# A change to a kernel

A Trainium2 kernel in raw Bass. Each change is traced through the code before it is run; then its result is given, and at the end why.

## The inputs

From the reference program:

~~~python
D_MODEL = 1024
BATCH = 1
SEQ = 512
DEPTH = 1
DEC_BATCH = 8
DEC_SEQ = 4
PAST_LEN = 2048
PAGE_SIZE = 128
ATT_HEADS = 8
ATT_KV_HEADS = 2
ATT_HEAD_DIM = 64
ATT_GROUP = ATT_HEADS // ATT_KV_HEADS
WINDOW = 128
ROPE_THETA = 10000.0
DN_HEADS = 4
DN_HEAD_DIM = 128
CONV_WIDTH = 4
DN_CHUNK = 64
MEM_LEN = 256
X_HEADS = 4
X_HEAD_DIM = D_MODEL // X_HEADS
N_KEYS = 128
N_EXPERTS = N_KEYS * N_KEYS
PEER_HEADS = 8
PEER_QDIM = 256
PEER_TOPK = 16
PEER_BLOCK = 128
LN_EPS = 1e-5
RMS_EPS = 1e-6
NEG_INF = -1e30
DEEPNORM_ALPHA = (2 * DEPTH) ** 0.25
DEEPNORM_BETA = (8 * DEPTH) ** -0.25
ATT_Q = ATT_HEADS * ATT_HEAD_DIM
ATT_KV = ATT_KV_HEADS * ATT_HEAD_DIM
DN_W = DN_HEADS * DN_HEAD_DIM
MIX_WIDTH = ATT_Q + DN_W
CONV_CH = 3 * DN_W
IN_SIZES = (ATT_Q, ATT_KV, ATT_KV, CONV_CH, DN_HEADS, DN_HEADS, DN_W)
IN_SPLITS = tuple(int(s) for s in np.cumsum(IN_SIZES)[:-1])
kernel_name = 'hymba_swa_gdn_peer_step'
~~~

The reference program's inputs, by name, type and shape:

~~~text
x_prompt: float32 [1, 512, 1024]
x_sample: float32 [8, 4, 1024]
cache_swa_k: float32 [1, 8, 128, 2, 64]
cache_swa_v: float32 [1, 8, 128, 2, 64]
state_dn: float32 [1, 8, 4, 128, 128]
state_dn_conv: float32 [1, 8, 3, 1536]
cache_mem_k: float32 [1, 8, 256, 4, 256]
cache_mem_v: float32 [1, 8, 256, 4, 256]
mem_prompt: float32 [1, 256, 1024]
w_in: float32 [1, 1024, 2824]
w_conv: float32 [1, 4, 1536]
dn_a_log: float32 [1, 4]
dn_dt_bias: float32 [1, 4]
dn_norm_g: float32 [1, 128]
attn_sinks: float32 [1, 8]
w_o: float32 [1, 1024, 1024]
ln1_g: float32 [1, 1024]
ln1_b: float32 [1, 1024]
w_cq: float32 [1, 1024, 1024]
w_ck: float32 [1, 1024, 1024]
w_cv: float32 [1, 1024, 1024]
w_co: float32 [1, 1024, 1024]
ln2_g: float32 [1, 1024]
ln2_b: float32 [1, 1024]
w_pq: float32 [1, 1024, 8, 256]
peer_keys1: float32 [1, 128, 128]
peer_keys2: float32 [1, 128, 128]
peer_u: float32 [1, 16384, 1024]
peer_v: float32 [1, 16384, 1024]
ln3_g: float32 [1, 1024]
ln3_b: float32 [1, 1024]
~~~

## The kernel

This version passes the check below. Parts that the changes do not touch are left out, as marked.

~~~python
from contextlib import ExitStack
import concourse.bass as bass
from concourse import mybir
F32 = mybir.dt.float32
F32R = mybir.dt.float32r
U32 = mybir.dt.uint32
ALU = mybir.AluOpType
ACT = mybir.ActivationFunctionType
AX = mybir.AxisListType.X
P = 128
D = 1024
KD = D // P
SEQ = 512
NB, NL = 8, 4
SAMP = NB * NL
TOK = SEQ + SAMP
HALF = TOK // 2
NT = 5
ROWS = [P, P, P, P, SAMP]
# ... lines 20 to 22 left out
MEM = 256
XH = 4
NK = 128
PH, TOPK = 8, 16
# ... lines 27 to 38 left out
K_ID = _cols(P)
# ... lines 40 to 56 left out
A_X = A_CST + K_N
A_XT = A_X + NT * D
A_FREE = A_XT + KD * TOK
# ... lines 60 to 94 left out
class Steps:
    def __init__(self, sem):
        self.sem, self.n = sem, 0
    def on(self, eng):
        self.eng = eng
        return self
# ... lines 101 to 104 left out
def words(c, at, *shape, rows=P):
    n = 1
    for s in shape:
        n *= s
    start = max(x for x in c.tensors if x <= at)
    v = c.tensors[start][0:rows, at - start:at - start + n]
    return shaped(v, *shape)
def shaped(v, *shape):
    if len(shape) == 1:
        return v
    names = "abcd"[:len(shape)]
    return v.rearrange(f"p ({' '.join(names)}) -> p {' '.join(names)}", **dict(zip(names, shape)))
def cst(c, at, n, rows=P):
    return c.tensors[0][0:rows, A_CST + at:A_CST + at + n]
def over(ap, axis, shape):
    return ap.unsqueeze(axis).broadcast_to(shape)
def bank(c, i, n=512, rows=P):
    return c.ps[0:rows, 512 * i:512 * i + n]
# ... lines 123 to 130 left out
A_RING = A_CW + CCH * 28
# ... lines 132 to 143 left out
def phase_project(c):
    nc, d = c.nc, c.dram
    xa = words(c, A_X, NT, D)
# ... lines 147 to 153 left out
    ring = words(c, A_RING, 4, KD, 520)
    hc = words(c, A_HC, CCH, PADW)
    hcs = hc[:, :, 3 + SEQ:].rearrange("p c (b j) -> p c b j", j=7)
    ident = cst(c, K_ID, P)
    plan = projection_plan()
    first, last = {}, {}
# ... lines 160 to 278 left out
A_MIX = A_CT + NT * CONV
# ... lines 280 to 296 left out
def phase_window(c):
# ... lines 298 to 315 left out
    ident = cst(c, K_ID, P)
    memt, w_mem = words(c, A_MEMT, KD, MEM), words(c, A_SIL, M_RING, KD, XD)
    mem, made = [mixt[:, k, 0:512] for k in range(4)], [mixt[:, k, 0:512].rearrange("p (m c) -> p m c", m=2) for k in range(4)]
# ... lines 319 to 322 left out
    turned, turned_out = c.sem("turned"), c.sem("turned_out")
# ... lines 324 to 334 left out
    with nc.Block(no_gpsimd_drain=True) as block:
# ... lines 336 to 374 left out
        def _(pe):
# ... lines 376 to 415 left out
            def scores(u):
# ... lines 417 to 420 left out
                for j in range(4):
                    lo = 0 if n else P
                    o = bank(c, 2 * (u % 2) + j // 2)[:, 256 * (j % 2) + lo:256 * (j % 2) + 256]
                    keys = qt[hp, 4, P * n - P + lo:P * n + P]
# ... lines 425 to 436 left out
            def values(u):
                n, kv = units[u]
                halves = (0, 1) if n else (1,)
                pe.wait_ge(pt_out, u + 1)
                if u:
                    pe.wait_ge(av_out, u)
                for j in range(4):
                    for h in halves:
                        v = ha[:, n - 1 + h, 640 + HD * kv:704 + HD * kv]
                        ins = pe.matmul(bank(c, 6)[:, HD * j:HD * j + HD], pt[:, 4 * h + j], v,
                                        start=(h == halves[0]), stop=(h == 1))
                ins.then_inc(av_done, 1)
# ... lines 449 to 649 left out
def phase_delta(c):
# ... lines 651 to 658 left out
    at = [A_SM3]
    def small(*shape):
# ... lines 661 to 675 left out
    ident = cst(c, K_ID, P)
# ... lines 677 to 698 left out
    with nc.Block(no_gpsimd_drain=True) as block:
# ... lines 700 to 711 left out
        def _(pe):
# ... lines 713 to 748 left out
            def first(i):
# ... lines 750 to 1050 left out
        self.c, self.xa, self.gb = c, words(c, A_X, NT, D), gain_bias
# ... lines 1052 to 1080 left out
def turn_x(pe, c, n, h, o):
    xa, ident, r = words(c, A_X, NT, D), cst(c, K_ID, P), ROWS[n]
    for j in range(4):
        k = 4 * h + j
        ins = pe.transpose(bank(c, o)[:, r * j:r * j + r], xa[0:r, n, P * k:P * k + P], ident[0:r, 0:r])
# ... lines 1086 to 1107 left out
def phase_mix(c):
    nc, d = c.nc, c.dram
    xa, xt, mix = words(c, A_X, NT, D), words(c, A_XT, KD, TOK), words(c, A_MIX, NT, D)
    w_o, w_cq, w_co = (words(c, a, KD, D) for a in (R0, R1, R2))
    mkt, mv, mk = words(c, L_MKT, KD, MEM), words(c, L_MV, 2, D), words(c, L_Q, 2, D)
    ident = cst(c, K_ID, P)
# ... lines 1114 to 1121 left out
    with nc.Block(no_gpsimd_drain=True) as block:
# ... lines 1123 to 1162 left out
        def _(act):
            for g, (kind, n, h, who) in enumerate(plan):
# ... lines 1165 to 1170 left out
                if kind == "mix":
                    r = ROWS[n]
                    cols = tile_cols(n)
# ... lines 1174 to 1195 left out
X_K, X_V = R1, R1 + 2 * 2 * D
X_KT = L_MEMT
X_QM = L_G
assert MEM * XH == D and X_P + 2 * D <= R1 and X_KT + 2 * KD * MEM <= L_MKT
def phase_cross(c):
    nc, d = c.nc, c.dram
    xa, xt, ot = words(c, A_X, NT, D), words(c, A_XT, KD, TOK), words(c, A_XT, KD, TOK)
# ... lines 1203 to 1205 left out
    ks, kt = words(c, X_K, 2, 2 * D), words(c, X_KT, 2, KD * MEM)
# ... lines 1207 to 1209 left out
    ident = cst(c, K_ID, P)
# ... lines 1211 to 1222 left out
    with nc.Block(no_gpsimd_drain=True) as block:
# ... lines 1224 to 1388 left out
        def _(v):
# ... lines 1390 to 1406 left out
            v.tensor_tensor(qm[:], over(q[:, :, SEQ:TOK], 1, [P, NB, KD, SAMP]), over(bm, 2, [P, NB, KD, SAMP]), ALU.mult).then_inc(qm_set, 1)
# ... lines 1408 to 1425 left out
            v.tensor_tensor(pm[:], over(ps, 1, [P, NB, 2 * XH, SAMP]), over(bm, 2, [P, NB, 2 * XH, SAMP]), ALU.mult).then_inc(pm_set, 1)
            for n in range(NT + 1):
                if n < NT:
                    r = ROWS[n]
                    for h in range(2):
                        v.wait_ge(od, 2 * n + h + 1)
                        x = xa[0:r, n, 512 * h:512 * h + 512]
                        v.scalar_tensor_tensor(x, x, ALPHA, bank(c, 4 + 2 * (n % 2) + h, 512, r), ALU.mult, ALU.add).then_inc(resid, 1)
# ... lines 1434 to 1437 left out
HI, LO = 0, 1
QUADS = P // SAMP
def plain(ap):
    return ap.bitcast(F32)
# ... lines 1442 to 1446 left out
        ins = pe.matmul(out, w[LO], m[HI], start=False, stop=stop and k == last)
# ... lines 1448 to 1456 left out
def phase_scores(c):
    nc, d = c.nc, c.dram
    xt, xr = words(c, A_XT, KD, TOK), shaped(c.xr[:, :], 2, KD, TOK)
# ... lines 1460 to 1462 left out
    ident = cst(c, K_ID, P)
# ... lines 1464 to 1468 left out
    PAIRS = 3
    with nc.Block(no_gpsimd_drain=True) as block:
# ... lines 1471 to 1480 left out
        def _(pe):
# ... lines 1482 to 1486 left out
            def queries(h):
                pe.wait_ge(w_lo, h + 1)
                for i in range(4):
# ... lines 1490 to 1493 left out
                    cols = slice(HALF * half, HALF * half + HALF)
# ... lines 1495 to 1497 left out
            def scores(h):
# ... lines 1499 to 1501 left out
                for i in range(PAIRS):
                    if h:
                        pe.wait_ge(score_out, PAIRS * h - PAIRS + i + 1)
# ... lines 1505 to 1515 left out
        def _(act):
            for k in range(KD):
                act.copy(xr[:, HI, k], xt[:, k]).then_inc(x_hi, 1)
            act.wait_ge(keys_turned, 1)
            act.copy(keyt[:], bank(c, 7, 2 * NK).rearrange("p (i k) -> p i k", i=2)).then_inc(keys_out, 1)
            def split(h):
# ... lines 1522 to 1524 left out
                act.copy(wr[:, h % 2, HI], w[:, h % 4]).then_inc(w_hi, 1)
            split(0)
            for h in range(PH):
                if h + 1 < PH:
                    split(h + 1)
                for i in range(4):
                    act.wait_ge(q_done, 4 * h + i + 1)
                    if h >= 2 and i == 0:
                        act.wait_ge(scored, PAIRS * (h - 1))
# ... lines 1534 to 1541 left out
        def _(v):
            for k in range(KD):
                v.wait_ge(x_hi, k + 1)
                v.tensor_tensor(xr[:, LO, k], xt[:, k], plain(xr[:, HI, k]), ALU.subtract).then_inc(x_lo, 1)
            def split(h):
                v.wait_ge(w_hi, h + 1)
                v.tensor_tensor(wr[:, h % 2, LO], w[:, h % 4], plain(wr[:, h % 2, HI]), ALU.subtract).then_inc(w_lo, 1)
            split(0)
            split(1)
            for h in range(PH):
                if h + 2 < PH:
                    split(h + 2)
                for i in range(PAIRS):
                    v.wait_ge(scored, PAIRS * h + i + 1)
# ... lines 1556 to 1559 left out
                    ins.then_inc(score_out, 1)
TG = 32
GT = 3
# ... lines 1563 to 1568 stand in the diff
NQ = NK // UG
QG = TG // 4
QT = 2
BEFORE = NQ - QT * NTG
# ... lines 1573 to 1579 stand in the diff
H_E = H_R + 2 * D
H_T = H_E
H_V = H_E + PH * 256
# ... lines 1583 to 1595 stand in the diff
SLOTS = (F_LAST, F_LAST + D, H_R, H_R + D, H_RX)
RING = len(SLOTS)
def after(eng, sem, n):
    if not isinstance(n, int) or n > 0:
        eng.wait_ge(sem, n)
# ... lines 1601 to 1607 left out
def looped(eng, first, stop, last, body):
    for i in range(first):
        body(i, i % 2)
    span(eng, first, stop, body)
    for i in range(stop, last):
        body(i, i % 2)
# ... lines 1614 to 1650 stand in the diff
        def body(tg, slot):
            for i in range(QT):
# ... lines 1653 to 1664 stand in the diff
                    if not isinstance(q, int) or q + 1 < NQ:
                        load(q + 1, 1 - slot)
                else:
                    if not isinstance(q, int) or q > 0:
# ... lines 1669 to 1675 stand in the diff
            def tokens(tg, slot, j):
                if j == 1 and (not isinstance(tg, int) or tg > 0):
                    store_gates(tg - 1, 1 - slot)
# ... lines 1679 to 1686 stand in the diff
            store_gates(NTG - 1, (NTG - 1) % 2)
            for i in range(2):
                sp.wait_ge(hid_stored[i], 16 * (NQ // 2))
                sp.wait_ge(gates_stored[i], 16 * (NTG // 2))
# ... lines 1691 to 1713 stand in the diff
                pass
            def group(q, slot, b, between=nothing, afterwards=nothing):
                n = q * UG + b
                if b == 0:
                    turn(n + 1, slot, 1)
                elif not isinstance(q, int) or q + 1 < NQ:
                    pe.wait_ge(u_in[1 - slot], loads(q + 1, 1 - slot))
                    turn(n + 1, 1 - slot, 0)
# ... lines 1722 to 1733 stand in the diff
            pe.wait_ge(u_in[0], 16)
            turn(0, 0, 0)
            looped(pe, 2, BEFORE - 2, BEFORE - 1, lambda q, slot: [group(q, slot, b) for b in range(UG)])
# ... lines 1737 to 1743 left out
            group(BEFORE - 1, 1, 0, nothing, sums_of_gates)
            group(BEFORE - 1, 1, 1)
            def body(tg, slot):
# ... lines 1747 to 1761 stand in the diff
                    keep(n + 1, 1 - b)
# ... lines 1763 to 1769 stand in the diff
            def tokens(tg, slot, j):
                if j == 0:
                    after(act, gates_stored[slot], loads(tg, slot) - 16)
                for i in range(EACH * j, EACH * j + EACH):
                    act.wait_ge(made, tg * QG + (i + 1))
                    act.copy(gst[slot][:, :, 4 * i:4 * i + 4].rearrange("p k t -> p t k"), bank(c, 6 + i % 2).rearrange("p (t k) -> p t k", t=4)).then_inc(gkept, 1)
# ... lines 1776 to 1779 left out
            for i, n in enumerate((4, GT)):
                act.wait_ge(ids_set, i + 1)
                act.activation(gates_of[n], kept[:, n, 2], ACT.Exp).then_inc(exp_s, 1)
            span(act, GATES_AT, BEFORE - 2, both)
            both(BEFORE - 2, 0)
            for n in range(4):
                act.wait_ge(pairs_turned, n + 1)
                act.copy(kt[:, 0:3, P * n:P * n + DENSE[n]], bank(c, 6 + n % 2, 3 * P).rearrange("p (i t) -> p i t", i=3)[:, :, 0:DENSE[n]]).then_inc(pairs_out, 1)
# ... lines 1788 to 1796 stand in the diff
            for no in range(ROWSETS):
# ... lines 1798 to 1825 stand in the diff
                spent[0] += cost
                spent[1] += cost
                if spent[1] >= DOT_EVERY:
                    spent[1] -= DOT_EVERY
                    if dots[0] < upto:
                        dot()
# ... lines 1832 to 1839 stand in the diff
                    for g in range(groups):
                        ins = v.max(vals(g)[:, k], values(g))
                        if g == groups - 1:
# ... lines 1843 to 1849 left out
                    if half == 0:
                        for g in range(groups):
                            ins = v.match_replace(values(g), vals(g)[:, k], values(g), LOWEST)
                            if g == groups - 1:
                                step(ins)
# ... lines 1855 to 1861 stand in the diff
                v.tensor_tensor(c3[:, :, 2:9], over(b2[:, 0, :, 1:8], 3, [P, PH, 7, 8]), over(b2[:, 1, :, 0:8], 2, [P, PH, 7, 8]), ALU.add)
                step(v.tensor_tensor(c3[:, :, 9], b2[:, 0, :, 8:16], b2[:, 1, :, 0:1].broadcast_to([P, PH, 8]), ALU.add))
                between(1.8, upto)
# ... lines 1865 to 1876 left out
                v.tensor_scalar(hif, hif, -1.0, 0.0, ALU.add, ALU.max)
                step(v.tensor_tensor(lof, lof, tail, ALU.subtract))
                between(0.8, upto)
# ... lines 1880 to 1904 stand in the diff
            for i in range(QUADS):
# ... lines 1906 to 1959 stand in the diff
V_RING = 4
O_V = A_FREE
# ... lines 1962 to 1965 left out
O_END = O_R + (V_RING - 1) * D
O_A = A_XT
# ... lines 1968 to 1981 stand in the diff
    v_hi, v_lo, gated_set, g_hi, g_lo, out_done = (s("expert_" + x) for x in (
        "v_high_set", "v_low_set", "gated", "gated_high_set", "gated_low_set", "out_done"))
    row_in, row_used, ffn_made, ffn_out = [s(f"value_row_in{i}") for i in range(V_RING)], s("value_row_used"), s("sample_ffn_made"), s("sample_ffn_out")
# ... lines 1985 to 1987 left out
    with nc.Block(no_gpsimd_drain=True) as block:
        @block.sync
        def _(sp):
            def body(g, slot):
                for e in range(2):
                    after(sp, v_lo, (g - 1) * GB + (2 * e + 2))
                    sp.dma_start(vv[:, e], v_rows[:, bass.ds(g * GB + 2 * e, 2)]).then_inc(v_in[e], 16)
                    if e == 0:
# ... lines 1996 to 2002 stand in the diff
            def body(g, slot):
                for b in range(GB):
# ... lines 2005 to 2007 left out
                    for k in range(KD):
                        for x, y in ((HI, HI), (HI, LO), (LO, HI)):
                            ins = pe.matmul(bank(c, k, DN), vr[:, slot, x, D * b + P * k:D * b + P * k + P], gr[:, slot, y, TOK * b:TOK * b + DN],
                                            start=isinstance(n, int) and n == 0 and x == y,
# ... lines 2012 to 2018 stand in the diff
                ins = pe.matmul(bank(c, 6 + h, 512, SAMP), cst(c, K_SEL, SAMP), acc[:, 512 * h:512 * h + 512], start=True, stop=True)
            ins.then_inc(ffn_made, 1)
# ... lines 2021 to 2033 left out
        def _(act):
            def body(g, slot):
                for b in range(GB):
# ... lines 2037 to 2040 left out
                    act.copy(vr[:, slot, HI, D * b:D * b + D], vv[:, b // 2, b % 2]).then_inc(v_hi, 1)
                    act.wait_ge(gated_set, n + 1)
                    act.copy(gr[:, slot, HI, TOK * b:TOK * b + DN], gated[:, b % 2]).then_inc(g_hi, 1)
            looped(act, STATIC, NG - TAIL, NG, body)
            act.wait_ge(out_done, NK)
            for k in range(0, KD, 2):
                act.copy(turned_out[:, k], bank(c, k, DN)).then_inc(out_act, 1)
            act.wait_ge(ffn_made, 1)
            for h in range(2):
                ins = act.copy(ffn_s[:, 512 * h:512 * h + 512], bank(c, 6 + h, 512, SAMP))
            ins.then_inc(ffn_out, 1)
# ... lines 2052 to 2066 stand in the diff
                    if no in (0, PAIRS_EACH):
                        ins = v.tensor_scalar(into, row, g, None, ALU.mult)
# ... lines 2069 to 2075 stand in the diff
                    n = g * GB + b
                    v.wait_ge(v_hi, n + 1)
                    v.tensor_tensor(vr[:, slot, LO, D * b:D * b + D], vv[:, b // 2, b % 2], plain(vr[:, slot, HI, D * b:D * b + D]),
                                    ALU.subtract).then_inc(v_lo, 1)
                    if b == 0:
                        v.wait_ge(g_in[slot], loads(g, slot))
                        v.wait_ge(h_in[slot], loads(g, slot))
# ... lines 2083 to 2093 stand in the diff
            v.wait_ge(out_dve, KD // 2)
def phase_finish(c):
    nc, d = c.nc, c.dram
    xa, ffn_s = words(c, A_X, NT, D), words(c, FFN_S, D, rows=SAMP)
    ln = LayerNorm(c, "ln3", words(c, A_FREE, 2 * D), A_FREE + 2 * D)
    resid, stored = c.sem("ffn_residual_set"), c.sem("y_stored")
    with nc.Block(no_gpsimd_drain=True) as block:
        @block.sync
        def _(sp):
            ln.load(sp, d.ln3_g, d.ln3_b)
            for n in range(NT):
                sp.wait_ge(ln.normed, n + 1)
                dst = d.y_prompt[0, P * n:P * n + P] if n < 4 else d.y_sample.rearrange("b l d -> (b l) d")
                sp.dma_start(dst, xa[0:ROWS[n], n]).then_inc(stored, 16)
# ... lines 2108 to 2113 left out
        def _(v):
            step = c.dve_step.on(v)
            for n in range(NT + 1):
                if n < NT:
                    r = ROWS[n]
                    for h in range(2):
                        x = xa[0:r, n, 512 * h:512 * h + 512]
                        more = bank(c, 2 * n + h) if n < 4 else ffn_s[:, 512 * h:512 * h + 512]
                        v.scalar_tensor_tensor(x, x, ALPHA, more, ALU.mult, ALU.add).then_inc(resid, 1)
# ... lines 2123 to 2135 left out
def run_phases(c, phases):
    nc = c.nc
    for phase in phases:
        own = []
        c.sem = lambda name: own.append(nc.alloc_semaphore(name)) or own[-1]
# ... lines 2141 to 2143 left out
def hymba_step(nc, dram):
    with ExitStack() as ctx:
# ... lines 2146 to 2148 left out
        c.dve_step = Steps(c.shared_sem("dve_step"))
        c.act_step = Steps(c.shared_sem("act_step"))
        c.gates_dram = nc.dram_tensor("gates", (P, NTG, NK, TG), F32)[:, :, :, :]
        c.hidden_dram = nc.dram_tensor("hidden", (P, NK, TOK), F32)[:, :, :]
        c.tensors = {0: ctx.enter_context(nc.sbuf_tensor("kept", [P, A_FREE], F32))}
# ... lines 2154 to 2199 left out
~~~

## The check

Each version is built for the chip and then run in the instruction-level simulator with its race detector on. The run must end, and the outputs must be finite and agree with the reference within bounds. A version can fail by a data race, a semaphore race, a deadlock, NaN or inf, wrong values, a read of memory that it has not written, or a refusal by the build. The simulator fills memory that was never written with NaN and refuses most reads of bytes that still belong to an earlier tile.

## Change 1, to the kernel above

~~~diff
--- before.py
+++ after.py
@@ -1563,6 +1563,9 @@
 HALVES = 2
 GATHERED = P // HALVES
 DN = SEQ - GATHERED
+HN = SEQ - P
+OCT = 8
+BF16 = mybir.dt.bfloat16
 DENSE = [P, P, P, P - GATHERED]
 NTG = DN // TG
 UG = 2
@@ -1573,7 +1576,7 @@
 EACH = QG // (QT * UG)
 PAIRS = PH * TOPK
 PAIRS_EACH, PAIRS_HALF = PAIRS // QUADS, PAIRS // HALVES
-ROWSETS = PAIRS_EACH + PAIRS_HALF
+ROWSETS, V_ROWSETS = PAIRS_EACH + PAIRS, PAIRS_EACH + PAIRS_HALF
 WIDE = 10 * 8
 H_U = F_SC_END
 H_R = H_U + 2 * UG * D
@@ -1583,13 +1586,17 @@
 H_B = H_V + 3 * 256
 H_K = H_B + 6 * 128
 H_X = H_K + NT * 3 * 128
-H_XG = H_X + D
-H_END = H_XG + D
+H_HOT = H_X + D
+H_END = H_HOT + D
+H_K1, H_KT16 = H_B, H_B + 512
 H_G = A_XT
-H_C = H_G + 2 * UG * DN
+H_C = H_G + 2 * UG * HN
 H_RX = H_C + PH * WIDE
-PICKS = A_FREE - 3 * ROWSETS
-assert H_RX + D <= PICKS
+H_I8 = H_RX + D
+P_IDS = A_FREE - 2 * ROWSETS - PAIRS_HALF - V_ROWSETS
+P_HID, P_VIDS = P_IDS + ROWSETS, P_IDS + 2 * ROWSETS
+P_GATE = P_VIDS + PAIRS_HALF
+assert H_I8 + OCT * NK // 2 <= P_IDS and OCT * NK // 2 <= 512 and H_KT16 + DN // 2 <= H_K
 F_GST = (F_SC, F_SC + NK * TG)
 F_LAST = F_SC + 4 * 16 * NK
 assert 2 * NK * TG <= F_LAST - F_SC and 2 * DN <= H_K - H_V and 4 * DN <= PH * 256
@@ -1614,37 +1621,47 @@
 def loads(i, slot):
     return 16 * (i // 2 + 1) if isinstance(i, int) else (i - slot) * 8 + 16
 GATES_AT = 24
-DOT_EVERY, LOW_EVERY = 2.2, 2.3
+DOT_EVERY, LOW_EVERY = 2.2, 4.4
+FIRST_MADE = HN // TG
+TAIL_FROM = NTG - 4
+assert FIRST_MADE - 1 >= TAIL_FROM and FIRST_MADE % 2 == 0
 DOTS_BY = {4: 0, GT: 16, 0: 32, 1: 40, 2: 48}
 def phase_hidden(c):
     nc, d = c.nc, c.dram
     xr = shaped(c.xr[:, :], 2, KD, TOK)
     xa, sc = words(c, A_X, NT, D), words(c, F_SC, NT, 16, NK)
-    u, hid = words(c, H_U, 2, UG, D), words(c, H_G, 2, UG, DN)
+    u, hid = words(c, H_U, 2, UG, D), words(c, H_G, 2, UG, HN)
     utr = shaped(c.utr[:, :], 2, 2, KD, P)
-    best, where, wheref = words(c, H_V, 16, 16), words(c, H_V + 256, 256).bitcast(U32), words(c, H_V + 512, 16, 16)
+    best, where, keys16 = words(c, H_V, 16, 16), words(c, H_V + 256, 256).bitcast(U32), words(c, H_V + 512, 128).bitcast(BF16)
     where = where.rearrange("p (g k) -> p g k", g=16)
-    cand, hot16 = words(c, H_C, PH, WIDE), words(c, H_E, PH, 256)
+    cand, hot16 = words(c, H_C, PH, WIDE), words(c, H_E, 2 * D).bitcast(BF16)
     row = [words(c, H_B + 128 * i, 128) for i in range(6)]
     top, pair, hi, lo, hif, lof = row[0], row[1].bitcast(U32), row[2].bitcast(U32), row[3].bitcast(U32), row[4], row[5]
     tail, second = row[2], row[3]
+    places = words(c, H_B + 512, 2, PAIRS)
     kept, kt = words(c, H_K, NT, 3, 128), words(c, H_T, 4, DN)
     gate, inv = words(c, H_V, DN), words(c, H_V + DN, DN)
-    hot, gst = shaped(plain(c.hot[:, :]), 2, 3, 4 * P), [words(c, a, NK, TG) for a in F_GST]
+    firm = plain(c.hot[:, :])
+    hot2, gated = [firm[:, 0:OCT * P], firm[:, 2 * OCT * P:3 * OCT * P]], [firm[:, OCT * P:2 * OCT * P], words(c, H_HOT, OCT * P)]
+    gst = [words(c, a, NK, TG) for a in F_GST]
+    hot1 = words(c, H_K1, OCT * NK // 2).bitcast(BF16).rearrange("p (k t) -> p k t", t=OCT)
+    iota8 = words(c, H_I8, OCT * NK // 2).bitcast(BF16).rearrange("p (k t) -> p k t", t=OCT)
+    first16 = words(c, H_KT16, DN // 2).bitcast(BF16)
     ident, iota, one_head = cst(c, K_ID, P), cst(c, K_IOTA, NK), cst(c, K_HEAD, P)
-    xs, xg, ring = words(c, H_X, D), words(c, H_XG, D), [words(c, a, D) for a in SLOTS]
+    xs, ring = words(c, H_X, D), [words(c, a, D) for a in SLOTS]
     small = plain(c.gate_hi[:, :])
-    eid, head_sum, gates_of, half_gates = small[:, 0:PAIRS], small[:, PAIRS:PAIRS + PH], {4: small[:, 256:384], GT: small[:, 384:512]}, small[:, 136:136 + PAIRS_HALF]
-    eid_int = eid.bitcast(U32)
-    ids, hid_s, gate_q = words(c, PICKS, ROWSETS).bitcast(U32), words(c, PICKS + ROWSETS, ROWSETS), words(c, PICKS + 2 * ROWSETS, ROWSETS)
+    eid, head_sum, gates_of = small[:, 0:PAIRS], small[:, PAIRS:PAIRS + PH], {4: small[:, 256:384], GT: small[:, 384:512]}
+    ids, hid_s = words(c, P_IDS, ROWSETS).bitcast(U32), words(c, P_HID, ROWSETS)
+    v_ids, gate_q = words(c, P_VIDS, PAIRS_HALF).bitcast(U32), words(c, P_GATE, V_ROWSETS)
     s = c.sem
     u_in, hid_stored, gates_stored = ([s(f"{x}{i}") for i in range(2)] for x in ("expert_u_in", "hidden_stored", "gates_stored"))
     turned, ut_kept, ut_low, hid_done, gelu_done = (s("expert_" + x) for x in ("u_turned", "u_kept", "u_low_set", "hidden_done", "gelu_done"))
     picked, pairs_turned, pairs_out, exps, sums, gates_set = (s("peer_" + x) for x in (
         "tile_picked", "pairs_turned", "pairs_turned_out", "gate_exps", "gate_sums", "gates_set"))
-    hot_set, hot_first, made, gkept = s("one_hots_set"), s("first_one_hots_set"), s("gates_made"), s("gates_kept")
+    hot_set, hot_first, made, gkept = s("gated_one_hots_set"), s("first_one_hots_set"), s("gates_made"), s("gates_kept")
     xs_in, ids_set, exp_s, gelu_s = s("sample_x_in"), s("expert_ids_set"), s("gathered_gate_exps"), s("gathered_gelu")
-    ids_moved, gates_moved, halves_set = s("half_ids_moved"), s("half_gates_moved"), s("gathered_gates_divided")
+    ids_moved, gates_moved = s("half_ids_moved"), s("half_gates_moved")
+    products_set, products_turned, products_out = s("gathered_products_set"), s("gathered_products_turned"), s("gathered_products_out")
     row_in, row_used, gated_s = [s(f"expert_row_in{i}") for i in range(RING)], s("expert_row_used"), s("gathered_gates_set")
     u_rows = d.peer_u[0].rearrange("(b a) d -> a b d", a=P)
     def token_groups(eng, group, tokens):
@@ -1653,12 +1670,12 @@
                 for b in range(UG):
                     group(tg * QT + (BEFORE + i), i, b)
                     tokens(tg, slot, i * UG + b)
-        looped(eng, 2, NTG - 2, NTG, body)
+        looped(eng, 2, TAIL_FROM, NTG, body)
     with nc.Block(no_gpsimd_drain=True) as block:
         @block.sync
         def _(sp):
             def load(q, slot):
-                after(sp, turned, q * (2 * UG) - 2 * UG)
+                after(sp, turned, q * UG - UG)
                 sp.dma_start(u[:, slot], u_rows[:, bass.ds(q * UG, UG)]).then_inc(u_in[slot], 16)
             def group(q, slot, b):
                 if b == 0:
@@ -1669,7 +1686,7 @@
                         store(q - 1, 1 - slot)
             def store(q, slot):
                 sp.wait_ge(gelu_done, q * UG + UG)
-                sp.dma_start(c.hidden_dram[:, bass.ds(q * UG, UG), 0:DN], hid[:, slot]).then_inc(hid_stored[slot], 16)
+                sp.dma_start(c.hidden_dram[:, bass.ds(q * UG, UG), 0:HN], hid[:, slot]).then_inc(hid_stored[slot], 16)
             def store_gates(tg, slot):
                 sp.wait_ge(gkept, tg * QG + QG)
                 sp.dma_start(c.gates_dram[:, bass.ds(tg, 1)].rearrange("p g k t -> p (g k) t"), gst[slot]).then_inc(gates_stored[slot], 16)
@@ -1679,8 +1696,6 @@
             load(0, 0)
             for i in range(QUADS):
                 sp.dma_start(xs[SAMP * i:SAMP * i + SAMP], xa[0:SAMP, 4]).then_inc(xs_in, 16)
-            for i in range(HALVES):
-                sp.dma_start(xg[GATHERED * i:GATHERED * i + GATHERED], xa[P - GATHERED:P, GT]).then_inc(xs_in, 16)
             looped(sp, 2, BEFORE, BEFORE, lambda q, slot: [group(q, slot, b) for b in range(UG)])
             token_groups(sp, group, tokens)
             store(NQ - 1, (NQ - 1) % 2)
@@ -1691,23 +1706,21 @@
         @block.tensor
         def _(pe):
             def turn(n, slot, b):
-                for h in range(2):
-                    after(pe, ut_low, 2 * n - 3 + h)
-                    for j in range(4):
-                        k = 4 * h + j
-                        ins = pe.transpose(bank(c, 4 * b + h)[:, P * j:P * j + P], u[:, slot, b, P * k:P * k + P], ident)
-                    ins.then_inc(turned, 1)
+                after(pe, ut_low, n - 1)
+                for k in range(KD):
+                    ins = pe.transpose(bank(c, 4 * b, D)[:, P * k:P * k + P], u[:, slot, b, P * k:P * k + P], ident)
+                ins.then_inc(turned, 1)
             def hidden(n, b, between, afterwards):
-                pe.wait_ge(ut_kept, 2 * n + 2)
+                pe.wait_ge(ut_kept, n + 1)
                 after(pe, gelu_done, n - 1)
-                o = bank(c, 2 + b, DN)
+                o = bank(c, 2 + b, HN)
                 for k in range(KD):
-                    pe.matmul(o, utr[:, b, HI, k], xr[:, HI, k, 0:DN], start=(k == 0), stop=False)
-                    pe.matmul(o, utr[:, b, HI, k], xr[:, LO, k, 0:DN], start=False, stop=False)
+                    pe.matmul(o, utr[:, b, HI, k], xr[:, HI, k, 0:HN], start=(k == 0), stop=False)
+                    pe.matmul(o, utr[:, b, HI, k], xr[:, LO, k, 0:HN], start=False, stop=False)
                 between()
-                pe.wait_ge(ut_low, 2 * n + 2)
+                pe.wait_ge(ut_low, n + 1)
                 for k in range(KD):
-                    ins = pe.matmul(o, utr[:, b, LO, k], xr[:, HI, k, 0:DN], start=False, stop=(k == KD - 1))
+                    ins = pe.matmul(o, utr[:, b, LO, k], xr[:, HI, k, 0:HN], start=False, stop=(k == KD - 1))
                 ins.then_inc(hid_done, 1)
                 afterwards()
             def nothing():
@@ -1722,12 +1735,19 @@
                 hidden(n, b, between, afterwards)
             def tokens(tg, i):
                 g = tg * QG + i
-                pe.wait_ge(hot_set, g + 1)
+                slot, first = i // 2 % 2, i % 2 * 4
+                if first == 0:
+                    pe.wait_ge(hot_set, tg * (QG // 2) + (i // 2 + 1))
                 after(pe, gkept, g - 1)
                 for t in range(4):
-                    k2, gated = (hot[:, i % 2, x, P * t:P * t + P] for x in (0, 2))
-                    ins = pe.matmul(bank(c, 6 + i % 2)[:, P * t:P * t + P], k2, gated, start=True, stop=True)
+                    cols = slice(P * (first + t), P * (first + t) + P)
+                    ins = pe.matmul(bank(c, 6 + i % 2)[:, P * t:P * t + P], hot2[slot][:, cols], gated[slot][:, cols], start=True, stop=True)
                 ins.then_inc(made, 1)
+            def turn_products(upto):
+                pe.wait_ge(products_set, 1)
+                pe.wait_ge(gkept, upto)
+                pe.transpose(bank(c, 6, P), hid_s[:, PAIRS_EACH:], ident).then_inc(products_turned, 1)
+                pe.wait_ge(products_out, 1)
             def sums_of_gates():
                 pe.wait_ge(exps, 1)
                 pe.matmul(bank(c, 6, DN), one_head, gate, start=True, stop=True).then_inc(sums, 1)
@@ -1747,15 +1767,18 @@
                 for i in range(QT):
                     for b in range(UG):
                         at = (i * UG + b) * EACH
-                        group(tg * QT + (BEFORE + i), i, b, lambda: tokens(tg, at), lambda: tokens(tg, at + 1))
-            looped(pe, 2, NTG - 2, NTG, body)
+                        def between():
+                            if isinstance(tg, int) and tg == FIRST_MADE - 1 and at == EACH:
+                                turn_products(tg * QG + at)
+                            tokens(tg, at)
+                        group(tg * QT + (BEFORE + i), i, b, between, lambda: tokens(tg, at + 1))
+            looped(pe, 2, TAIL_FROM, NTG, body)
         @block.scalar
         def _(act):
             def keep(n, b):
                 after(act, hid_done, n - 1)
-                for h in range(2):
-                    act.wait_ge(turned, 2 * n + 1 + h)
-                    act.copy(utr[:, b, HI, 4 * h:4 * h + 4], bank(c, 4 * b + h).rearrange("p (k a) -> p k a", k=4)).then_inc(ut_kept, 1)
+                act.wait_ge(turned, n + 1)
+                act.copy(utr[:, b, HI], bank(c, 4 * b, D).rearrange("p (k a) -> p k a", k=KD)).then_inc(ut_kept, 1)
             def group(q, slot, b):
                 n = q * UG + b
                 if b == 0 or not isinstance(q, int) or q + 1 < NQ:
@@ -1763,7 +1786,7 @@
                 if b == 0:
                     after(act, hid_stored[slot], loads(q, slot) - 16)
                 act.wait_ge(hid_done, n + 1)
-                act.activation(hid[:, slot, b], bank(c, 2 + b, DN), ACT.Gelu_apprx_tanh).then_inc(gelu_done, 1)
+                act.activation(hid[:, slot, b], bank(c, 2 + b, HN), ACT.Gelu_apprx_tanh).then_inc(gelu_done, 1)
             def both(q, slot):
                 for b in range(UG):
                     group(q, slot, b)
@@ -1788,9 +1811,16 @@
             act.wait_ge(pairs_out, 4)
             act.activation(gate, kt[:, 2], ACT.Exp).then_inc(exps, 1)
             both(BEFORE - 1, 1)
-            token_groups(act, group, tokens)
-            act.wait_ge(row_used, ROWSETS)
-            act.activation(hid_s, hid_s, ACT.Gelu_apprx_tanh).then_inc(gelu_s, 1)
+            def group_and_gathered(q, slot, b):
+                if isinstance(q, int) and q == BEFORE + QT * (FIRST_MADE - 1):
+                    if b == 0:
+                        act.wait_ge(row_used, ROWSETS)
+                        act.activation(hid_s, hid_s, ACT.Gelu_apprx_tanh).then_inc(gelu_s, 1)
+                    else:
+                        act.wait_ge(products_turned, 1)
+                        act.copy(kt[:, 3, HN:DN], bank(c, 6, DN - HN)).then_inc(products_out, 1)
+                group(q, slot, b)
+            token_groups(act, group_and_gathered, tokens)
         @block.gpsimd
         def _(pool):
             pool.wait_ge(ids_set, 1)
@@ -1798,28 +1828,28 @@
                 i = no % RING
                 if no == PAIRS_EACH:
                     pool.wait_ge(ids_set, 2)
-                    pool.dma_start(ids[0:GATHERED, PAIRS_EACH:], eid_int[P - GATHERED:P, 0:PAIRS_HALF]).then_inc(ids_moved, 16)
-                    pool.wait_ge(ids_moved, 16)
+                    pool.dma_start(v_ids[0:GATHERED], ids[P - GATHERED:P, PAIRS_EACH:PAIRS_EACH + PAIRS_HALF]).then_inc(ids_moved, 16)
                 after(pool, row_used, no - RING + 1)
                 pool.indirect_dma_start(out=ring[i], out_offset=None, in_=d.peer_u[0],
                                         in_offset=bass.IndirectOffsetOnAxis(ap=ids[:, no:no + 1], axis=0)).then_inc(row_in[i], 16)
-            pool.wait_ge(halves_set, 1)
-            pool.dma_start(half_gates[0:GATHERED], gates_of[GT][P - GATHERED:P, 0:PAIRS_HALF]).then_inc(gates_moved, 16)
+            pool.wait_ge(products_set, 1)
+            pool.dma_start(gate_q[0:GATHERED, PAIRS_EACH:], hid_s[P - GATHERED:P, PAIRS_EACH:PAIRS_EACH + PAIRS_HALF]).then_inc(gates_moved, 16)
+            pool.wait_ge(ids_moved, 16)
+            pool.wait_ge(gates_moved, 16)
         @block.vector
         def _(v):
             step = c.dve_step.on(v)
             lows, dots, spent = [0], [0], [0.0, 0.0]
-            def low_half():
-                n, h = lows[0] // 2, lows[0] % 2
-                k = slice(4 * h, 4 * h + 4)
-                v.wait_ge(ut_kept, lows[0] + 1)
-                v.tensor_tensor(utr[:, n % 2, LO, k], bank(c, 4 * (n % 2) + h).rearrange("p (k a) -> p k a", k=4), plain(utr[:, n % 2, HI, k]),
+            def low():
+                n = lows[0]
+                v.wait_ge(ut_kept, n + 1)
+                v.tensor_tensor(utr[:, n % 2, LO], bank(c, 4 * (n % 2), D).rearrange("p (k a) -> p k a", k=KD), plain(utr[:, n % 2, HI]),
                                 ALU.subtract).then_inc(ut_low, 1)
                 lows[0] += 1
             def dot():
                 no = dots[0]
                 v.wait_ge(row_in[no % RING], 16 * (no // RING + 1))
-                v.scalar_tensor_tensor(ring[no % RING], ring[no % RING], 1.0, xs if no < PAIRS_EACH else xg, ALU.mult, ALU.mult,
+                v.scalar_tensor_tensor(ring[no % RING], ring[no % RING], 1.0, xs if no < PAIRS_EACH else xa[:, GT], ALU.mult, ALU.mult,
                                        accum_out=hid_s[:, no:no + 1]).then_inc(row_used, 1)
                 dots[0] += 1
             def between(cost, upto):
@@ -1832,8 +1862,8 @@
                         spent[0] += 1.3
                 if spent[0] >= LOW_EVERY:
                     spent[0] -= LOW_EVERY
-                    if lows[0] < 2 * UG * BEFORE - 2:
-                        low_half()
+                    if lows[0] < UG * BEFORE - 1:
+                        low()
             def best16(values, vals, idx, groups, cost, upto):
                 for half in range(2):
                     k = slice(8 * half, 8 * half + 8)
@@ -1855,7 +1885,7 @@
                             between(cost, upto)
             def pick(n, upto):
                 best16(lambda g: sc[:, n, g], lambda g: best[:, g], lambda g: where[:, g], 16, 0.35, upto)
-                v.tensor_copy(wheref, where)
+                v.tensor_copy(keys16.rearrange("p (g k) -> p g k", g=16), where)
                 b2 = best.rearrange("p (h s) k -> p s h k", s=2)
                 c3 = cand.rearrange("p h (r k) -> p h r k", k=8)
                 v.tensor_tensor(cand[:, :, 0:16], b2[:, 0, :, 0:1].broadcast_to([P, PH, 16]), b2[:, 1], ALU.add)
@@ -1880,25 +1910,29 @@
                 v.tensor_tensor(hif, hif, tail, ALU.add)
                 step(v.tensor_tensor(lof, lof, second, ALU.add))
                 between(0.8, upto)
-                for i, x in enumerate((hif, lof)):
-                    h3 = hot16.rearrange("p h (k j) -> p (h k) j", j=16)
-                    h4 = hot16.rearrange("p h (k j) -> p h k j", j=16)
-                    keys = wheref.rearrange("p (h s) k -> p s h k", s=2)[:, i]
-                    step(v.tensor_tensor(h3, over(x, 2, [P, 128, 16]), over(iota[:, 0:16], 1, [P, 128, 16]), ALU.is_equal))
-                    between(2.6, upto)
-                    step(v.tensor_tensor(h4, h4, over(keys, 2, [P, PH, 16, 16]), ALU.mult))
-                    between(2.6, upto)
-                    ins = v.tensor_reduce(kept[:, n, i], h3, AX, ALU.add)
-                    if i == 0:
+                spots = hot16.rearrange("p (s r j) -> p s r j", s=2, j=16)
+                step(v.tensor_tensor(spots, over(places, 3, [P, 2, PAIRS, 16]), over(over(iota[:, 0:16], 1, [P, PAIRS, 16]), 1, [P, 2, PAIRS, 16]),
+                                     ALU.is_equal))
+                between(4.5, upto)
+                for i in range(2):
+                    h4 = spots[:, i].rearrange("p (h k) j -> p h k j", h=PH)
+                    keys = keys16.rearrange("p (h s k) -> p s h k", s=2, k=16)[:, i]
+                    ins = v.tensor_tensor(h4, h4, over(keys, 2, [P, PH, 16, 16]), ALU.mult)
+                    if i:
                         step(ins)
-                        between(2.5, upto)
-                return ins
+                    between(1.3, upto)
+                tree = hot16.rearrange("p (r j) -> p r j", j=16)
+                for w, cost in ((8, 1.3), (4, 0.75), (2, 0.5)):
+                    step(v.tensor_tensor(tree[:, :, 0:w], tree[:, :, 0:w], tree[:, :, w:2 * w], ALU.add))
+                    between(cost, upto)
+                return v.tensor_tensor(kept[:, n, 0:2].rearrange("p s r -> p (s r)"), tree[:, :, 0], tree[:, :, 1], ALU.add)
             def divided(n, i):
                 v.wait_ge(exp_s, i + 1)
                 g3 = gates_of[n].rearrange("p (h k) -> p h k", h=PH)
                 step(v.tensor_reduce(head_sum, g3, AX, ALU.add))
                 step(v.reciprocal(head_sum, head_sum))
                 return v.tensor_tensor(g3, g3, over(head_sum, 2, [P, PH, TOPK]), ALU.mult)
+            v.tensor_copy(iota8, over(iota, 2, [P, NK, OCT]))
             pick(4, DOTS_BY[4]).then_inc(picked, 1)
             v.wait_ge(picked, 1)
             step(v.scalar_tensor_tensor(eid, kept[:, 4, 0], float(NK), kept[:, 4, 1], ALU.mult, ALU.add))
@@ -1906,54 +1940,55 @@
                 r = slice(SAMP * i, SAMP * i + SAMP)
                 ins = v.tensor_copy(ids[r, 0:PAIRS_EACH], eid[r, PAIRS_EACH * i:PAIRS_EACH * i + PAIRS_EACH])
             ins.then_inc(ids_set, 1)
-            v.wait_ge(xs_in, 16 * (QUADS + HALVES))
+            v.wait_ge(xs_in, 16 * QUADS)
             pick(GT, DOTS_BY[GT]).then_inc(picked, 1)
             v.wait_ge(picked, 2)
             step(v.scalar_tensor_tensor(tail, kept[:, GT, 0], float(NK), kept[:, GT, 1], ALU.mult, ALU.add))
-            v.tensor_copy(eid_int[:, 0:PAIRS_HALF], tail[:, 0:PAIRS_HALF])
-            r = slice(P - GATHERED, P)
-            v.tensor_copy(ids[r, PAIRS_EACH:], tail[r, PAIRS_HALF:]).then_inc(ids_set, 1)
+            v.tensor_copy(v_ids[P - GATHERED:P], tail[P - GATHERED:P, PAIRS_HALF:])
+            v.tensor_copy(ids[:, PAIRS_EACH:], tail).then_inc(ids_set, 1)
             for n in range(3):
                 pick(n, DOTS_BY[n]).then_inc(picked, 1)
                 v.wait_ge(picked, n + 3)
                 if n == 1:
-                    while lows[0] < 2 * UG * GATES_AT + 2 and lows[0] < 2 * UG * BEFORE - 2:
-                        low_half()
+                    while lows[0] < UG * GATES_AT + 1 and lows[0] < UG * BEFORE - 1:
+                        low()
                     step(divided(4, 0))
-                    divided(GT, 1).then_inc(halves_set, 1)
-            while lows[0] < 2 * UG * BEFORE:
-                low_half()
+                    step(divided(GT, 1))
+            while lows[0] < UG * BEFORE:
+                low()
             v.wait_ge(sums, 1)
             step(v.reciprocal(inv, bank(c, 6, DN)))
+            v.tensor_copy(first16, kt[:, 0])
             v.tensor_tensor(kt[:, 3], gate, inv, ALU.mult).then_inc(gates_set, 1)
             v.wait_ge(gates_set, 1)
-            low_half()
-            low_half()
-            for tg in range(NTG):
-                for j in range(QG):
-                    g = tg * QG + j
-                    after(v, made, g - 1)
-                    k1s, k2s, gates = (over(kt[:, i, TG * tg + 4 * j:TG * tg + 4 * j + 4], 2, [P, 4, P]) for i in (0, 1, 3))
-                    keys = over(iota, 1, [P, 4, P])
-                    k2, k1, gated = (hot[:, j % 2, x].rearrange("p (t k) -> p t k", t=4) for x in range(3))
-                    v.tensor_tensor(k1, keys, k1s, ALU.is_equal).then_inc(hot_first, 1)
-                    v.tensor_tensor(k2, keys, k2s, ALU.is_equal)
-                    v.wait_ge(hot_first, g + 1)
-                    v.tensor_tensor(gated, k1, gates, ALU.mult).then_inc(hot_set, 1)
-                    if lows[0] < 2 * NK:
-                        low_half()
-                    if j % EACH and dots[0] < ROWSETS:
-                        dot()
-            v.wait_ge(gelu_s, 1)
-            v.wait_ge(gates_moved, 16)
-            r = slice(0, GATHERED)
-            v.tensor_tensor(gate_q[r, PAIRS_EACH:], hid_s[r, PAIRS_EACH:], half_gates[r], ALU.mult)
-            r = slice(P - GATHERED, P)
-            v.tensor_tensor(gate_q[r, PAIRS_EACH:], hid_s[r, PAIRS_EACH:], gates_of[GT][r, PAIRS_HALF:], ALU.mult)
-            for i in range(QUADS):
-                r = slice(SAMP * i, SAMP * i + SAMP)
-                ins = v.tensor_tensor(gate_q[r, 0:PAIRS_EACH], hid_s[r, 0:PAIRS_EACH], gates_of[4][r, PAIRS_EACH * i:PAIRS_EACH * i + PAIRS_EACH], ALU.mult)
-            ins.then_inc(gated_s, 1)
+            low()
+            before, octets = dots[0], QG // 2 * (FIRST_MADE - 1)
+            for o in range(NTG * QG // 2):
+                t0, slot = OCT * o, o % 2
+                if t0 == HN:
+                    v.wait_ge(products_out, 1)
+                after(v, made, 2 * (o - 1))
+                after(v, hot_set, o)
+                v.tensor_tensor(hot1, iota8, over(first16[:, t0:t0 + OCT], 1, [P, NK, OCT]), ALU.is_equal).then_inc(hot_first, 1)
+                v.tensor_tensor(hot2[slot].rearrange("p (t k) -> p t k", t=OCT), over(iota, 1, [P, OCT, NK]),
+                                over(kt[:, 1, t0:t0 + OCT], 2, [P, OCT, NK]), ALU.is_equal)
+                v.wait_ge(hot_first, o + 1)
+                v.tensor_tensor(gated[slot].rearrange("p (t k) -> p t k", t=OCT), hot1.rearrange("p k t -> p t k"),
+                                over(kt[:, 3, t0:t0 + OCT], 2, [P, OCT, NK]), ALU.mult).then_inc(hot_set, 1)
+                if lows[0] < NK:
+                    low()
+                while dots[0] < min(ROWSETS, before - (before - ROWSETS) * (o + 1) // octets):
+                    dot()
+                if o == octets + 1:
+                    v.wait_ge(gelu_s, 1)
+                    v.tensor_tensor(hid_s[:, PAIRS_EACH:], hid_s[:, PAIRS_EACH:], gates_of[GT], ALU.mult).then_inc(products_set, 1)
+                    v.wait_ge(products_set, 1)
+                    r = slice(P - GATHERED, P)
+                    v.tensor_copy(gate_q[r, PAIRS_EACH:], hid_s[r, PAIRS_EACH + PAIRS_HALF:])
+                    for i in range(QUADS):
+                        r = slice(SAMP * i, SAMP * i + SAMP)
+                        ins = v.tensor_tensor(gate_q[r, 0:PAIRS_EACH], hid_s[r, 0:PAIRS_EACH], gates_of[4][r, PAIRS_EACH * i:PAIRS_EACH * i + PAIRS_EACH], ALU.mult)
+                    ins.then_inc(gated_s, 1)
             v.wait_ge(gated_s, 1)
 GB = 4
 NG = NK // GB
@@ -1968,14 +2003,14 @@
 FFN_S = O_A
 O_AG = O_A + D
 O_RX = O_AG + D
-assert O_RX + D <= PICKS
+assert O_RX + D <= P_IDS
 def phase_combine(c):
     nc, d = c.nc, c.dram
     vv, gt, ht, gated = words(c, O_V, 2, 2, D), words(c, O_G, 2, NTG, GB, TG), words(c, O_H, 2, GB, DN), words(c, O_GH, 2, DN)
     vr, gr = shaped(c.vr[:, :], 2, 2, GB * D), shaped(c.gr[:, :], 2, 2, GB * TOK)
     ring = [words(c, a, D) for a in (O_R, O_R + D, O_R + 2 * D, O_RX)]
     acc, acc_g, ffn_s, turned_out = words(c, O_A, D), words(c, O_AG, D), words(c, FFN_S, D, rows=SAMP), words(c, O_G, KD, DN)
-    ids, gate_q = words(c, PICKS, ROWSETS).bitcast(U32), words(c, PICKS + 2 * ROWSETS, ROWSETS)
+    ids, v_ids, gate_q = words(c, P_IDS, ROWSETS).bitcast(U32), words(c, P_VIDS, PAIRS_HALF).bitcast(U32), words(c, P_GATE, V_ROWSETS)
     ident = cst(c, K_ID, P)
     s = c.sem
     v_in, g_in, h_in = ([s(f"{x}_in{i}") for i in range(2)] for x in ("expert_v", "gates", "hidden"))
@@ -1996,7 +2031,7 @@
                         after(sp, g_lo, (g - 1) * GB)
                         sp.dma_start(gt[:, slot].rearrange("p g b t -> p g (b t)"),
                                      c.gates_dram[:, :, bass.ds(g * GB, GB)].rearrange("p g b t -> p g (b t)")).then_inc(g_in[slot], 16)
-                        sp.dma_start(ht[:, slot], c.hidden_dram[:, bass.ds(g * GB, GB), 0:DN]).then_inc(h_in[slot], 16)
+                        sp.dma_start(ht[:, slot, :, 0:HN], c.hidden_dram[:, bass.ds(g * GB, GB), 0:HN]).then_inc(h_in[slot], 16)
             looped(sp, STATIC, NG - TAIL, NG, body)
         @block.tensor
         def _(pe):
@@ -2012,7 +2047,7 @@
                                             stop=isinstance(n, int) and n == NK - 1 and x == LO)
                     ins.then_inc(out_done, 1)
             looped(pe, STATIC, NG - TAIL, NG, body)
-            pe.wait_ge(row_used, ROWSETS)
+            pe.wait_ge(row_used, V_ROWSETS)
             pe.wait_ge(out_act, KD // 2)
             pe.wait_ge(out_dve, KD // 2)
             for h in range(2):
@@ -2052,15 +2087,17 @@
             act.wait_ge(ffn_out, 1)
         @block.gpsimd
         def _(pool):
-            for no in range(ROWSETS):
+            for no in range(V_ROWSETS):
                 after(pool, row_used, no - V_RING + 1)
+                rows_of = ids[:, no:no + 1] if no < PAIRS_EACH else v_ids[:, no - PAIRS_EACH:no - PAIRS_EACH + 1]
                 pool.indirect_dma_start(out=ring[no % V_RING], out_offset=None, in_=d.peer_v[0],
-                                        in_offset=bass.IndirectOffsetOnAxis(ap=ids[:, no:no + 1], axis=0)).then_inc(row_in[no % V_RING], 16)
+                                        in_offset=bass.IndirectOffsetOnAxis(ap=rows_of, axis=0)).then_inc(row_in[no % V_RING], 16)
         @block.vector
         def _(v):
             added = [0]
+            c.dve_step.on(v)(v.memset(ht[:, :, :, HN:DN], 1.0))
             def values(upto):
-                for no in range(added[0], min(upto, ROWSETS)):
+                for no in range(added[0], min(upto, V_ROWSETS)):
                     row, into, g = ring[no % V_RING], acc if no < PAIRS_EACH else acc_g, gate_q[:, no:no + 1]
                     v.wait_ge(row_in[no % V_RING], 16 * (no // V_RING + 1))
                     after(v, row_used, no)
@@ -2069,7 +2106,7 @@
                     else:
                         ins = v.scalar_tensor_tensor(into, row, g, into, ALU.mult, ALU.add)
                     ins.then_inc(row_used, 1)
-                added[0] = max(added[0], min(upto, ROWSETS))
+                added[0] = max(added[0], min(upto, V_ROWSETS))
             for g in range(NG):
                 slot = g % 2
                 for b in range(GB):
@@ -2083,11 +2120,11 @@
                     after(v, g_lo, n - 1)
                     v.tensor_tensor(gated[:, b % 2].rearrange("p (g t) -> p g t", t=TG), ht[:, slot, b].rearrange("p (g t) -> p g t", t=TG),
                                     gt[:, slot, :, b], ALU.mult).then_inc(gated_set, 1)
-                    values(-(-(n - 1) * ROWSETS // (NK - 4)))
+                    values(-(-(n - 1) * V_ROWSETS // (NK - 4)))
                     v.wait_ge(g_hi, n + 1)
                     v.tensor_tensor(gr[:, slot, LO, TOK * b:TOK * b + DN], gated[:, b % 2], plain(gr[:, slot, HI, TOK * b:TOK * b + DN]),
                                     ALU.subtract).then_inc(g_lo, 1)
-            values(ROWSETS)
+            values(V_ROWSETS)
             v.wait_ge(out_done, NK)
             for k in range(1, KD, 2):
                 v.tensor_copy(turned_out[:, k], bank(c, k, DN)).then_inc(out_dve, 1)
~~~

### Trace

1. The hunks in order.
- Constants: HN = 384 and OCT = 8 are added. ROWSETS becomes 32 + 128 = 160 and V_ROWSETS is 32 + 64 = 96. H_XG becomes H_HOT; H_K1, H_KT16, H_I8 and P_* are placed in SBUF.
- Loop constants: LOW_EVERY, FIRST_MADE, TAIL_FROM.
- phase_hidden views: `hid` narrows to HN, bf16 `keys16`/`hot16`/`hot1`/`iota8`/`first16`, `places`, `hot2`/`gated`, and new semaphores `products_*`.
- sp: `turned` now counts blocks, stores are HN wide, and the xg loads are gone.
- pe: one `turn` per block over two banks (0-1 or 4-5); `tokens` works per octet; `turn_products` uses bank 6.
- act: one `keep` per block; `group_and_gathered` waits on `row_used` and `products_turned`.
- pool: 160 row gathers, plus moves into `v_ids` and `gate_q`.
- vector: `low` replaces `low_half`; bf16 selection tree; octet loop; products inside the loop.
- phase_combine: `ht` is loaded for 0:HN and memset to 1.0 above that; `v_ids`; V_ROWSETS.

2. Constants by hand. GATHERED = 64, DN = 448, NTG = 14, NQ = 64, QG = 8, QT = 2, UG = 2, EACH = 2, and BEFORE = 64 - 28 = 36. FIRST_MADE = 384/32 = 12 and TAIL_FROM = 10, so `FIRST_MADE - 1 >= TAIL_FROM` holds as 11 >= 10.

3. Space in the A_XT region (8 x 544 = 4352 words). H_C is at 1536, H_RX at 2176, H_I8 at 3200, and `iota8` ends at 3712. P_IDS is at 4352 - 480 = 3872, and P_GATE + 96 lands on A_FREE. `hot1` covers H_B to +512 and `first16` covers +512 to +736, below H_K at +768. `hot16` is 2048 words, exactly H_E to H_V. These close.

4. Could `places` name the wrong words? `words(c, H_B + 512, 2, PAIRS)` is row[4] and row[5], which are hif and lof. They are written by `step(v.tensor_tensor(lof, lof, second, ALU.add))` and the line before it. The keys reach 127 and only one term of each 16 is nonzero, so bf16 is exact. Closed.

5. Do the per-block banks and `turned` counts hold? `turn(n)` waits for ut_low n - 1, so block n - 2, the last user of its banks, has been read by DVE. DVE's `low` waits for `ut_kept` n + 1, so ACT's read of the same banks is finished; the Trainium skill's PSUM page makes overlapping reads by two engines a collision, and this wait orders them. Each transpose writes 128 columns inside one bank. `load(q)` waits for turned >= 2q - 2, which covers both blocks of q - 2. Closed.

6. DVE's early lows. ACT stops before `act.wait_ge(ids_set, i + 1)` with group 47 done, so keep(48) has run and ut_kept = 49. The loop `while lows[0] < UG * GATES_AT + 1` asks for at most 49 lows, the last being n = 48. `between` caps at 71, whose last block is 70, kept in group 69. Lows past 49 before `ids_set` reaches 2 depend on costs partly left out. The selection cost falls (12.9 to 9.65 per pick), so a problem there is not indicated.

7. Lows entering the octet loop: `while lows[0] < UG * BEFORE` ends with 72 done. The single `low()` after `gates_set` does n = 72, so lows[0] = 73. Octet o therefore runs low n = 73 + o, waiting for `ut_kept` >= 74 + o. At o = 0 that is block 73, which ACT keeps in group 72 through `keep(n + 1, 1 - b)`. In general DVE octet o needs ACT group 72 + o to have begun and issued its keep.

8. Middle trip o = 20: low(93) needs keep(93), issued in group 92 = 72 + 20. PE's group 92 needs ut_low >= 93, which low(92) at o = 19 gave, and its tokens need hot_set 21, raised before the low at o = 20. No cycle here.

9. The dots: `octets` = 4 x 11 = 44. At o = 43 the bound is `before - (before - 160) * 44 // 44` = 160, so row_used reaches 160 in octet 43, after low(116). keep(116) is in ACT group 115, which has no new wait.

10. Does ACT's first added wait close? It fires at q = 36 + 22 = 58, b = 0, before group 116. It needs row_used 160, which DVE gives at o = 43 without needing group 116. Gelu runs, `gelu_s` = 1, and group 116 issues keep(117). DVE's low(117) at o = 44 then passes with ut_kept = 118. Closed.

11. ACT's second added wait: q = 58, b = 1, block n = 117. `act.wait_ge(products_turned, 1)` and the copy come before `group(q, slot, b)`, hence before keep(118). At this point ut_kept = 118.

12. Who raises `products_turned`? PE, in `turn_products`, called from `between` when `tg == FIRST_MADE - 1 and at == EACH`: tg = 11, i = 0, b = 1, at = 2, so also group 117. tg is a static int because the tail starts at 10. PE has already transposed block 118 and done the high matmuls of block 117. It then waits on `pe.wait_ge(products_set, 1)`. Its other wait, gkept 90, is met by ACT's tokens after group 116.

13. Who raises `products_set`? DVE, under `if o == octets + 1`, which is o = 45. Is a wait placed ahead of it in that octet? `after(v, made, 88)` is met by tg = 10's tokens, and `hot_set` 45 by the preceding octet. Then comes `if lows[0] < NK: low()` with lows[0] = 118: it waits for `ut_kept` >= 119, which is keep(118). Only after this `low` does the products block run.

14. The ring closes. DVE at o = 45 waits for keep(118). ACT is held at `products_turned` ahead of keep(118). PE is held at `products_set`. DVE raises `products_set` only after that low. Could another increment lift `ut_kept` to 119? Each `keep` adds exactly one, and group n calls only keep(n + 1); after group 116 the count is 118. Could lows be one behind? The `while` reaches 72 and the single `low()` makes 73, so no.

15. Remaining places. `ht[:, :, :, HN:DN]` is memset through the stepper before any product reads it, and the DMA covers only 0:HN. `v_ids` rows 0:64 come from the DMA after ids_set 2 and rows 64:128 from DVE; Pool waits on both moves before the phase ends. `hid_s` is written in all 160 columns. The transposed columns 0:64 match tokens 384 to 447. All of this is legal on the printed lines.

16. Weighing: the layout, precision and bank changes close. The wait ring of steps 11 to 14 depends on counts alone, not on timing, so it is met on every schedule. It comes before `y_prompt` and `y_sample` are produced. The forecast is that the three engines stop in group 117 / octet 45 and the run never ends.

Verdict before the run: it deadlocks (chance of passing: 4 in 100).

### Result

The version deadlocked.

~~~text
DeadlockException: Deadlock detected!
simulate(): machine quiescent with 13 timeline(s) still parked — deadlock:
  Core 0: DVE waits for ACT, ACT waits for PE, PE waits for DVE.
  The program has branches, so an instruction said to be still to come may never run.
  Core 0: DVE is stuck at I-11550 (TensorTensor, kernel.py:1846): expert_u_kept (Sem109) is 118 and must be >= 119. ACT I-9121 (TensorCopy, kernel.py:1781) would add 1, but comes 2 instructions after I-9118, where ACT is stuck; 9 more instructions would add to it.
  Core 0: ACT is stuck at I-9118 (TensorCopy, kernel.py:1821): gathered_products_turned (Sem132) is 0 and must be >= 1. PE I-8174 (Matmult, 
~~~

## Trying a fix

Steps 11 to 14 found this ring. The message's `expert_u_kept` 118 against 119 is DVE's `low` for block 118 at o = 45, and ACT's `gathered_products_turned` 0 against 1 is its second added wait; PE's line is cut. The products must be set before that `low`.

~~~diff
--- before.py
+++ after.py
@@ -1980,5 +1980,5 @@
                 while dots[0] < min(ROWSETS, before - (before - ROWSETS) * (o + 1) // octets):
                     dot()
-                if o == octets + 1:
+                if o == octets:
                     v.wait_ge(gelu_s, 1)
                     v.tensor_tensor(hid_s[:, PAIRS_EACH:], hid_s[:, PAIRS_EACH:], gates_of[GT], ALU.mult).then_inc(products_set, 1)
~~~

At o = 44 the block follows `low` for block 117, whose keep ACT issues after the gathered Gelu, so `gelu_s` is already raised, and all 160 dots ended at o = 43. `products_set` then precedes octet 45. PE's `gkept` 90 needs only `hot_set` 45, raised earlier in octet 44, so PE and ACT proceed to keep block 118. The remaining risk is a race or wrong values in the products path, hidden so far by the deadlock. Chance of passing: 87 in 100.

The patched version passed the check.

The run confirms that the ring is gone and that outputs are in bounds; the patched version was not run on a chip. The patch cures: it only places the products block one octet earlier, and the printed lines show no overlap given up. "`gkept` 90 needs only `hot_set` 45" is false: PE's second token call of group 116 also follows `ut_low` 117, raised in octet 43. No hunk is proven alone.

## Why change 1 failed

In in-order engines, an increment must not stand behind a wait whose own increment sits, on another engine, behind a wait that needs the first increment, directly or through further engines. The rule follows from program order and the counts.

Before the change, `keep` waited only on `turned` and `hid_done`, and ACT's gathered Gelu stood after `token_groups`, so its wait for `row_used` stood behind every keep, and there was no wait for `products_turned`. The `ids_set` waits for the gathered gates already stood ahead of later keeps.

A chip would hang too: the Trainium skill's page on debugging hangs lists unsatisfiable waits as a cause.

The trace in hindsight. The forecast of a deadlock was right, by the right cause. Steps 11 to 14 decided it, and the first run stopped where they said.

Step 9 holds and carries the repair as well: with the dots ended in octet 43, the gathered Gelu can be done before octet 44 reaches the products block, so the block could move there.

Step 6 leaned on costs partly left out; the runs got past those early lows. The pass of the patched version covers the layout, bank and bf16 steps in the simulator only. Step 1 is loose on PE's `tokens`: a call still makes four tokens, and only its wait for `hot_set` comes once an octet.

To carry over. When a new cross-engine handshake is put into a software-pipelined loop, count for each engine which periodic wait stands ahead of its increment in that trip, and check that the increment meeting that wait does not sit, on another engine, behind a wait that cannot be met until the first increment has come.
